# A change to a kernel

A Trainium2 kernel in Tile. Each change is traced through the code before it is run; then its result is given, and at the end why.

## The inputs

From the reference program:

~~~python
D_MODEL = 1024
BATCH = 1
SEQ = 256
DEPTH = 1
D_FF = 2816
HEAD_DIM = 64
NSA_HEADS = 8
NSA_KV_GROUPS = 2
NSA_HPG = NSA_HEADS // NSA_KV_GROUPS
CMP_BLOCK = 32
CMP_STRIDE = 16
CMP_HIDDEN = 256
SEL_BLOCK = 64
SEL_TOP_N = 16
SEL_Q_BLOCK = 64
WINDOW = 512
WIN_Q_BLOCK = 128
FOX_HEADS = 8
FOX_Q_BLOCK = 128
MEM_LEN = 256
MEM_HEADS = 4
MEM_HEAD_DIM = D_MODEL // MEM_HEADS
NUM_BUCKETS = 32
MAX_DISTANCE = 128
RMS_EPS = 1e-6
NEG_INF = -1e30
FORCE_BONUS = 1e4
NSA_Q = NSA_HEADS * HEAD_DIM
NSA_KV = NSA_KV_GROUPS * HEAD_DIM
FOX_W = FOX_HEADS * HEAD_DIM
IN_SPLITS = (NSA_Q, NSA_KV, NSA_KV, NSA_KV, NSA_KV, NSA_KV, NSA_KV, 3 * NSA_HEADS,
             FOX_W, FOX_W, FOX_W, FOX_HEADS, D_MODEL, D_MODEL)
IN_WIDTH = NSA_Q + 6 * NSA_KV + 3 * NSA_HEADS + 3 * FOX_W + FOX_HEADS + 2 * D_MODEL
DEPTH_2 = 2
N_A_LAYERS = DEPTH_2 // 2
N_B_LAYERS = DEPTH_2 - N_A_LAYERS
RWKV_HEADS = D_MODEL // HEAD_DIM
GN_EPS = 64e-5
N_Q_HEADS = D_MODEL // HEAD_DIM
N_KV_HEADS = 2
def setup_inputs(seed=0):
    out = dict(first_inputs(seed))
    for name, value in second_inputs(seed + 1).items():
        if name != "x":
            out[name + "_2"] = value
    return out
def setup_inputs(seed=0):
    import zlib
    import numpy as np
    out = dict(_drawn_inputs(seed))
    spreads = {}
    factors = {'ffn1_norm': 4.266,
     'mix_norm': 4.044,
     'cmp_pos_k': 4.257,
     'mem_q_norm': 8.0,
     'mem_kv_norm': 8.0,
     'ffn2_norm': 5.422,
     'ln_mix_2': 2.677,
     'a_w1_2': 8.0,
     'a_w2_2': 8.0,
     'a_gn_g_2': 5.337,
     'a_gn_b_2': 4.672,
     'kv_norm_2': 8.0,
     'k_gain_2': 8.0,
     'b_q_gain_2': 8.0,
     'b_sinks_2': 45.44}
    for name, (base, spread) in spreads.items():
        noise = np.random.default_rng([zlib.crc32(name.encode()), seed]).standard_normal(out[name].shape)
        drawn = base * np.exp(spread * noise) if base else spread * noise
        out[name] = __import__('jax').numpy.asarray(drawn.astype(out[name].dtype))
    for name, factor in factors.items():
        out[name] = (out[name] * factor).astype(out[name].dtype)
    return out
~~~

## The kernel

This version passes the check below. Parts that the changes do not touch are left out, as marked.

~~~python
import math
from contextlib import ExitStack
import numpy as np
import concourse.bass as bass
import concourse.tile as tile
from concourse import mybir
F32 = mybir.dt.float32
F32R = mybir.dt.float32r
BF = mybir.dt.bfloat16
U8 = mybir.dt.uint8
AF = mybir.ActivationFunctionType
OP = mybir.AluOpType
AX = mybir.AxisListType
P = 128
T = 256
D = 1024
KT = 8
CH = 2048
SUB = 1024
NCHUNK = 204
EPS = 1e-6
AHEAD = 2
SETS = dict(sqrt="sqrt_and_others", silu="silu_and_others", sigm="sigmoid_and_others",
            gelu="gelu_apprx_tanh_and_others", exp="natural_log_exp_and_others")
class Stream:
    def __init__(self, k, ap):
        self.k = k
        self.ap = ap
        self.plan = []
        self.pos = 0
        self.raw = None
        self.split = None
        self.ready = {}
    def start(self, load, use):
        t = self._chunk()
        n = CH // 4
        for i in range(4):
            load(i)
            self.k.nc.sync.dma_start(t[:, n * i:n * i + n], self.ap[0, :, n * i:n * i + n])
        for i in range(4):
            use(i)
            s, o = divmod(n * i, SUB)
            if o == 0:
                self.ready[s] = self._parts(s)
            self._cut(*self.ready[s], t[:, n * i:n * i + n], slice(o, o + n))
    def _parts(self, s):
        return tuple(self.k.wspl.tile([P, SUB], F32R, name=f"w{n}{s}", tag="w" + n) for n in "hl")
    def _cut(self, hi, lo, raw, z):
        self.k.nc.scalar.copy(hi[:, z], raw)
        self.k.nc.vector.tensor_tensor(lo[:, z], raw, hi[:, z], op=OP.subtract)
    def _room(self, w):
        if self.pos % SUB + w > SUB:
            self.pos += SUB - self.pos % SUB
    def _chunk(self):
        c = self.pos // CH
        if self.raw is None or self.raw[0] != c:
            assert c < self.ap.shape[0], "weights array too short"
            t = self.k.wraw.tile([P, CH], F32, name=f"wr{c}", tag="wr")
            if c:
                self.k.nc.sync.dma_start(t, self.ap[c])
            self.raw = (c, t)
        return self.raw[1]
# ... lines 63 to 78 left out
    def fresh(self):
        self.pos += -self.pos % SUB
    def rawblock(self, name, rows, cols, idx=None, p0=0):
        w = sum(n for _, n in cols)
        self._room(w)
        raw = self._chunk()
        o = self.pos % CH
        self.plan.append((self.pos, name, idx, rows if isinstance(rows, list) else [(rows, P)], cols, p0))
        self.pos += w
        return raw[:, o:o + w]
# ... lines 89 to 102 left out
def _offsets(items):
    off, o = {}, 0
    for n, w in items:
        off[n] = (o, w)
        o += w
    return off, o
CONST_ITEMS = [("ident", 128), ("ones", 128), ("mk2", 256), ("tri", 256), ("cmask", 32), ("cval", 1),
               ("reset", 256), ("bones", 128), ("cen", 128), ("smask", 128), ("eye64", 64), ("alibi", 256), ("lmask", 384)]
CONST_OFF, CONST_W = _offsets(CONST_ITEMS)
SETUP_ITEMS = [("ohr", 384), ("flip", 128), ("ohc", 1024)]
SETUP_OFF, SETUP_W = _offsets(SETUP_ITEMS)
VEC_ITEMS = [("ffn1_norm", 8), ("mix_norm", 8), ("mem_q_norm", 8), ("mem_kv_norm", 8), ("ffn2_norm", 8),
# ... lines 115 to 118 left out
VEC_OFF, VEC_W = _offsets(VEC_ITEMS)
NEG = -1e30
def bucket(dist):
    n = np.maximum(dist, 0)
    nf = np.maximum(n, 1).astype(np.float32)
    large = 16 + (np.log(nf / 16) / math.log(8.0) * 16).astype(np.int32)
    return np.where(n < 16, n, np.minimum(large, 31))
# ... lines 126 to 129 left out
    def put(a, off, n, v):
        v = np.asarray(v, np.float32)
        v = v.reshape(v.shape[0], -1)
        a[:v.shape[0], off[n][0]:off[n][0] + v.shape[1]] = v
# ... lines 134 to 160 left out
    sel = np.zeros((8, 8, P), np.float32)
    sel[np.arange(8), np.arange(8)] = 1.0
    return c, s, sel.reshape(8, 8 * P)
def vectors(inp):
    v = np.zeros((P, VEC_W), np.float32)
    def put(n, a):
        v[:a.shape[0], VEC_OFF[n][0]:VEC_OFF[n][0] + a.shape[1]] = a
# ... lines 168 to 187 left out
    put("k_gain", np.tile(np.asarray(inp["k_gain_2"]), 2)[:, None])
    put("q_gain", np.tile(np.asarray(inp["b_q_gain_2"])[0], 2)[:, None])
    put("sinks", np.repeat(np.asarray(inp["b_sinks_2"]), P, 0))
    return v
def loras(inp):
    a = np.concatenate([np.asarray(inp[f"a_{n}1_2"])[0] for n in "wag"], 1)
    b = np.concatenate([np.asarray(inp["a_w2_2"][0]), np.asarray(inp["a_a2_2"][0])], 0)
    return np.ascontiguousarray(a.reshape(KT, P, 288).transpose(1, 0, 2)), b
class K:
    def __init__(self, ctx, tc, a, out):
        self.ctx, self.tc, self.nc, self.a, self.out = ctx, tc, tc.nc, a, out
        e = ctx.enter_context
        self.con = e(tc.tile_pool(name="con", bufs=1))
        self.wraw = e(tc.tile_pool(name="wraw", bufs=3))
        self.wspl = e(tc.tile_pool(name="wspl", bufs=5))
        self.xp = e(tc.tile_pool(name="xp", bufs=2))
        self.W = Stream(self, a["wstream"])
        self.grp = [None, [], None]
        self.uid = 0
    def name(self, s):
        self.uid += 1
        return f"{s}_{self.uid}"
    def psA(self, s="A"):
        return self.ps.tile([P, 512], F32, name=self.name(s), tag="A")
    def psB(self, s="B"):
        return self.ps.tile([P, 512], F32, name=self.name(s), tag="B")
    def act(self, out, in_, func, group, **kw):
        if self.grp[0] != group:
            pre = self.nc.scalar.preload_act_table_set(SETS[group])
            for p in self.grp[1]:
                self.after(pre, p)
            self.grp = [group, [pre], pre]
        i = self.nc.scalar.activation(out, in_, func, **kw)
        self.after(i, self.grp[2])
        self.grp[1].append(i)
        return i
    def after(self, i, p):
        self.tc.add_manual_dep(
            i.ins, p.ins.name,
            mybir.DependencyInfo(mybir.DependencyClass.NoSync, mybir.DependencyReason.DATA),
            reason="order")
    def mm3(self, out, w, x, start, stop):
        wh, wl = w
        xh, xl = x
        i = self.nc.tensor.matmul(out, wh, xh, start=start, stop=False, skip_group_check=True)
        self.nc.tensor.matmul(out, wh, xl, start=False, stop=False, skip_group_check=True)
        self.nc.tensor.matmul(out, wl, xh, start=False, stop=stop, skip_group_check=True)
        return i
    def new_split(self):
        return tuple(self.xp.tile([P, KT, T], F32R, name=self.name("x" + n), tag="x" + n) for n in "hl")
    def split_tiles(self, xs, x, g, ks):
        nc = self.nc
        for k in ks:
            nc.scalar.activation(xs[0][:, k], x[:, k], AF.Copy, scale=g[:, k:k + 1])
            nc.vector.scalar_tensor_tensor(xs[1][:, k], x[:, k], g[:, k:k + 1], xs[0][:, k],
                                           op0=OP.mult, op1=OP.subtract)
    def norm_split(self, x, g):
        xs = self.new_split()
        self.split_tiles(xs, x, g, range(KT))
        return xs
    def stats(self, x, g=None):
        nc = self.nc
        s = self.wk.tile([P, T], F32, name=self.name("ss"), tag="ss", bufs=2)
        for u in range(2):
            sq = self.wk.tile([P, 4, T], F32, name=self.name("sq"), tag="sq", bufs=1)
# ... lines 253 to 258 left out
            d = s if u == 0 else self.wk.tile([P, T], F32, name=self.name("s2"), tag="s2", bufs=1)
# ... lines 260 to 262 left out
    def rstd(self, ss, scale=1.0 / D, out=None, ps=None):
        nc = self.nc
        ps = self.psB("ssb") if ps is None else ps
        nc.tensor.matmul(ps[:, :T], self.ones, ss, start=True, stop=True)
        r = self.wk.tile([P, T], F32, name=self.name("rs"), tag="rs", bufs=2) if out is None else out
        self.act(r, ps[:, :T], AF.Sqrt, "sqrt", scale=scale, bias=self.eps)
        nc.vector.reciprocal(r, r)
        return r
    def ffn(self, x, xs, rs, wg, wu, wd, F, side={}):
        nc, W = self.nc, self.W
        J = F // P
# ... lines 274 to 277 left out
        def down(j, hh, hl):
            for f in range(KT):
                w = W.block(wd, j * P, [(f * P, P)], idx=0)
                o = acc[f // 2][:, f % 2 * T:f % 2 * T + T]
                i = self.mm3(o, w, (hh, hl), start=(j == 0 and f % 2 == 0), stop=j == J - 1)
                if j == 0:
                    if f % 2 == 0:
                        firsts[f // 2] = i
                    else:
                        self.after(i, firsts[f // 2])
        def dense(j):
            gu = self.psB("gu")
            self.dense_2(gu, (wg, wu), [[(j * P, P)]] * 2, xs)
            return gu
        ahead = [dense(j) for j in range(AHEAD)]
        rs = rs()
        for j in range(J):
# ... lines 295 to 299 left out
            z = self.wk.tile([P, 2, T], F32, name=self.name("z"), tag="z")
            nc.vector.tensor_tensor(z, gu.rearrange("p (s t) -> p s t", s=2),
                                    rs[:, None, :].to_broadcast([P, 2, T]), op=OP.mult)
            h = self.wk.tile([P, T], F32, name=self.name("h"), tag="h")
            self.act(h, z[:, 0], AF.Silu, "silu")
            nc.vector.tensor_tensor(h, h, z[:, 1], op=OP.mult)
            hh = self.wk.tile([P, T], F32R, name=self.name("hh"), tag="hh")
            hl = self.wk.tile([P, T], F32R, name=self.name("hl"), tag="hl")
# ... lines 308 to 314 left out
    def col_rstd(self, ss, ps):
        nc = self.nc
        for t in range(2):
            nc.tensor.matmul(ps[:, t:t + 1], ss[:, t * P:t * P + P], self.ones[:, 0:1], start=True, stop=True)
        r = self.con.tile([P, 2], F32, name=self.name("rcol"))
        self.act(r, ps[:, 0:2], AF.Sqrt, "sqrt", scale=1.0 / D, bias=self.eps)
        nc.vector.reciprocal(r, r)
        return r
    def squares(self, x):
        for u in range(0, KT, 4):
            sq = self.wk.tile([P, 4, T], F32, name=self.name("sq"), tag="sq", bufs=1)
            for k in range(0, 4, 2):
                self.nc.scalar.activation(sq[:, k:k + 2], x[:, u + k:u + k + 2], AF.Square)
            for k in range(4):
                yield u + k, sq[:, k]
    def stats_cols(self, x, ps):
# ... lines 331 to 340 left out
        r = self.wk.tile([P, 2], F32, name=self.name("rcol"), tag="rcol", bufs=2)
# ... lines 342 to 344 left out
    def setup(self):
        nc, con = self.nc, self.con
        a = self.a
        self.cst = con.tile([P, CONST_OFF["lmask"][0]], F32, name="cst")
        o = CONST_OFF
        cs = lambda n: self.cst[:, o[n][0]:o[n][0] + o[n][1]]
        self.ident = cs("ident")
        self.ones = cs("ones")
        self.mk2 = cs("mk2")
        self.tri = cs("tri")
        self.cs = cs
        self.eps = con.tile([P, 1], F32, name="eps")
# ... lines 357 to 359 left out
        self.vec = con.tile([P, VEC_W], F32, name="vec")
        self.v = lambda n, k=None: (self.vec[:, VEC_OFF[n][0]:VEC_OFF[n][0] + VEC_OFF[n][1]] if k is None
                                    else self.vec[:, VEC_OFF[n][0] + k:VEC_OFF[n][0] + k + 1])
    def bias_tables(self, sp, pp):
        nc = self.nc
        n0 = SETUP_OFF["ohr"][1]
        st = sp.tile([P, SETUP_W - n0], F32, name="setup")
        nc.sync.dma_start(st, self.a["setup"][:, n0:])
        o = lambda n: st[:, SETUP_OFF[n][0] - n0:SETUP_OFF[n][0] + SETUP_OFF[n][1] - n0]
        tmp = self.wk.tile([P, 4, T], F32, name="sqb", tag="sq", bufs=1).rearrange("p k t -> p (k t)")
# ... lines 370 to 372 left out
        ps = pp.tile([P, 512], F32, name="fps", tag="B")
        nc.tensor.matmul(ps[0:8, 0:384], tbl[0:32, 0:8], ohr, start=True, stop=True)
        nc.vector.tensor_copy(fr, ps[0:8, 0:384])
        scr = self.dr.tile([8, 384], F32, name="fscr")
        nc.sync.dma_start(scr, fr)
        bp = sp.tile([P, 8, T], F32, name="bp", tag="b8")
# ... lines 379 to 382 left out
        self.bias = self.mixp.tile([P, 8, T], F32, name="bias")
        for h in range(0, 8, 2):
            ps = pp.tile([P, 512], F32, name=self.name("bps"), tag="B")
            nc.tensor.matmul(ps, o("flip"), bp[:, h:h + 2], start=True, stop=True)
            nc.vector.tensor_tensor(self.bias[:, h:h + 2], ps.rearrange("p (h t) -> p h t", h=2),
                                    self.mk2[:, None, :].to_broadcast([P, 2, T]), op=OP.add)
        ps = pp.tile([P, 512], F32, name="cps", tag="B")
        ohc = o("ohc").rearrange("p (q t) -> p q t", q=4)
# ... lines 391 to 394 left out
        self.cbias = self.mixp.tile([P, 2, 16, 8], F32, name="cbias")
        nc.vector.tensor_tensor(
            self.cbias, ps[:, 0:256].rearrange("p (t c h) -> p t c h", t=2, c=16),
            self.cs("cmask").rearrange("p (t c) -> p t c", t=2)[:, :, :, None].to_broadcast([P, 2, 16, 8]),
            op=OP.add)
    def dense_f(self, dst_ps, name, cols, xs, idx=0, kt=KT, rows=None):
        xh, xl = xs
        for k in range(kt):
            w = self.W.block(name, rows(k) if rows else k * P, cols, idx=idx)
            self.mm3(dst_ps, w, (xh[:, k], xl[:, k]), k == 0, k == kt - 1)
    def dense_2(self, ps, name, cols2, xs, idx=(0, 0), kt=KT, rows=None):
        xh, xl = xs
        names = name if isinstance(name, tuple) else (name, name)
        for k in range(kt):
            for s in range(2):
                w = self.W.block(names[s], rows(k) if rows else k * P, cols2[s], idx=idx[s])
                i = self.mm3(ps[:, s * T:s * T + T], w, (xh[:, k], xl[:, k]), k + s == 0, k == kt - 1)
                if k + s == 0:
                    first = i
                elif k == 0:
                    self.after(i, first)
    def dense_t(self, ps2, name, cols, xs, idx=0):
        xh, xl = xs
        n = sum(c for _, c in cols)
        for k in range(KT):
            wh, wl = self.W.block(name, k * P, cols, idx=idx)
            for t in range(2):
                o = ps2[t][:, 0:n]
                sl = slice(t * P, t * P + P)
                self.nc.tensor.matmul(o, xh[:, k, sl], wh, start=k == 0, stop=False, skip_group_check=True)
                self.nc.tensor.matmul(o, xh[:, k, sl], wl, start=False, stop=False, skip_group_check=True)
                self.nc.tensor.matmul(o, xl[:, k, sl], wh, start=False, stop=k == KT - 1, skip_group_check=True)
    def softmax(self, S, biases, gate, cmp, sink=None):
        nc, pp = self.nc, self.pp
        E = self.at.tile([P, 2, 384], F32, name=self.name("E"), tag="E")
        mx = self.at.tile([P, 6], F32, name=self.name("mx"), tag="mx")
        for b in range(2):
            nc.vector.tensor_tensor_reduce(
                out=E[:, b, 0:P], in0=S[:, b * 512:b * 512 + P], in1=biases[b][:, P:T], scale=1.0, scalar=-3e38,
                op0=OP.add, op1=OP.max, accum_out=mx[:, 2 * b:2 * b + 1])
            nc.vector.tensor_tensor_reduce(
                out=E[:, b, P:384], in0=S[:, b * 512 + P:b * 512 + 384], in1=biases[b], scale=1.0, scalar=-3e38,
                op0=OP.add, op1=OP.max, accum_out=mx[:, 2 * b + 1:2 * b + 2])
        n = 4
        if cmp is not None:
            n = 6
            Ec = self.at.tile([P, 2, 16], F32, name=self.name("Ec"), tag="Ec")
            for t in range(2):
                nc.vector.tensor_tensor_reduce(
                    out=Ec[:, t, 0:15], in0=S[:, 384 + 16 * t:399 + 16 * t], in1=self.cbias[:, t, 0:15, cmp],
                    scale=1.0, scalar=-3e38, op0=OP.add, op1=OP.max, accum_out=mx[:, 4 + t:5 + t])
        if sink is not None:
            sk = sink[:, :, None].to_broadcast([P, 2, 2])
            m4 = mx[:, 0:4].rearrange("p (b t) -> p b t", b=2)
            nc.vector.tensor_tensor(m4, m4, sk, op=OP.max)
        nm = self.at.tile([P, 6], F32, name=self.name("nm"), tag="nm")
        nc.vector.tensor_scalar(nm[:, 0:n], mx[:, 0:n], -1.0, None, op0=OP.mult)
        sm = self.at.tile([P, 6], F32, name=self.name("sm"), tag="sm")
        regs = []
        for b in range(2):
            regs += [E[:, b, 0:P], E[:, b, P:384]]
        if cmp is not None:
            regs += [Ec[:, 0, 0:15], Ec[:, 1, 0:15]]
        for i, r in enumerate(regs):
            self.act(r, r, AF.Exp, "exp", bias=nm[:, i:i + 1], accum_out=sm[:, i:i + 1])
        if sink is not None:
            es = self.at.tile([P, 2, 2], F32, name=self.name("es"), tag="es")
            nc.vector.tensor_tensor(es, nm[:, 0:4].rearrange("p (b t) -> p b t", b=2), sk, op=OP.add)
            self.act(es, es, AF.Exp, "exp")
            nc.vector.tensor_tensor(sm[:, 0:4], sm[:, 0:4], es.rearrange("p b t -> p (b t)"), op=OP.add)
        rr = self.at.tile([P, 6], F32, name=self.name("rr"), tag="rr")
        nc.vector.reciprocal(rr[:, 0:n], sm[:, 0:n])
        if gate is not None:
            for c0, gv in gate:
                nb_ = gv.shape[1] * gv.shape[2]
                o = rr[:, c0:c0 + nb_].rearrange("p (b t) -> p b t", t=2)
                nc.vector.tensor_tensor(o, o, gv, op=OP.mult)
        for i, r in enumerate(regs):
            nc.vector.tensor_scalar(r, r, rr[:, i:i + 1], None, op0=OP.mult)
        return E, None if cmp is None else Ec
    def weigh(self, E, Ec, vals, vc, O, p0):
        nc, pp = self.nc, self.pp
        cmp = Ec
        PT = pp.tile([P, 1024], F32, name=self.name("PT"), tag="PT", bufs=1)
        for b in range(2):
            for c in range(3):
                nc.tensor.transpose(PT[:, b * 512 + c * P:b * 512 + c * P + P], E[:, b, c * P:c * P + P], self.ident)
        if cmp is not None:
            for t in range(2):
                nc.tensor.transpose(PT[0:15, t * 512 + 384:t * 512 + 512], Ec[:, t, 0:15], self.ident)
        pt = self.at.tile([P, 2, 384], F32, name=self.name("pt"), tag="pt")
        nc.scalar.copy(pt, PT.rearrange("p (b c) -> p b c", b=2)[:, :, 0:384])
        if cmp is not None:
            ptc = self.at.tile([16, 2, P], F32, name=self.name("ptc"), tag="ptc")
            nc.scalar.copy(ptc[0:15], PT[0:15].rearrange("p (b c) -> p b c", b=2)[:, :, 384:512])
        one = p0[0] == p0[1]
        for c, sl in ((0, slice(0, T)), (1, slice(T, 384))):
            for b in range(2):
                nc.tensor.matmul(O[b][p0[b]:p0[b] + 64, c * P:T], vals[b][c], pt[:, b, sl], start=c == 0 and not (one and b),
                                 stop=c == 1 and not (one and (cmp is not None or b == 0)), skip_group_check=True)
        if cmp is not None:
            nc.tensor.matmul(O[0][p0[0]:p0[0] + 64, 0:T], vc, ptc[0:15], start=False, stop=True,
                             skip_group_check=True)
    def pipeline(self, units, depth, order=None):
        n = len(units)
        for i in range(n + depth - 1):
            for s in order or reversed(range(depth)):
                if 0 <= i - s < n:
                    next(units[i - s], None)
    def mixer(self, x, xs):
        nc, W = self.nc, self.W
        mp = self.mixp
        pp = self.pp
        dense = lambda tag="A": pp.tile([P, 512], F32, name=self.name("dn"), tag=tag, bufs=1 if tag in ("S", "PT") else 2)
# ... lines 509 to 511 left out
        ps = dense("O")
        rs = self.rstd(ss, ps=ps)
        rcol = self.col_rstd(ss, ps[:, T:2 * T])
        rsq = mp.tile([P, T], F32, name="rsq")
# ... lines 516 to 519 left out
        for s, nm in ((0, "posk"), (1, "posv")):
            z = self.wk.tile([P, 2, T], F32, name=f"z{nm}", tag="z")[:, :, 0:P]
# ... lines 522 to 526 left out
            fq = self.wk.tile([P, 4, T], F32, name=f"flat{nm}", tag="sq", bufs=1)
# ... lines 528 to 533 left out
            fhl = mp.tile([P, 2, 16, 30], F32R, name=f"fhl{nm}", tag="m4", bufs=6)
# ... lines 535 to 539 left out
        qn = mp.tile([P, 4, T], F32, name="qn", tag="m4", bufs=6)
        ksw = mp.tile([P, 2, T], F32, name="ksw")
        qf = mp.tile([P, 4, T], F32, name="qf", tag="m4", bufs=6)
        kf = mp.tile([P, 4, T], F32, name="kf", tag="m4", bufs=6)
        def pair(dst, cols2, scale, tag="A"):
            ps = dense(tag)
            for s in range(2):
                self.dense_f(ps[:, s * T:s * T + T], "mix_w_in", cols2[s], xs)
            nc.vector.tensor_tensor(dst, ps.rearrange("p (s t) -> p s t", s=2), scale, op=OP.mult)
# ... lines 549 to 551 left out
        ps = dense("PT")
        h1 = self.wk.tile([P, 2, T], F32, name="h1", tag="z")
        first = None
        for s, nm in ((0, "cmp_k"), (1, "cmp_v")):
            for i in range(16):
                wh, wl = W.block(nm + "_w1", i * P, [(0, T)], idx=0)
                fh, fl = flat[s]
                o = ps[0:30, s * T:s * T + T]
                m = nc.tensor.matmul(o, fh[:, i], wh, start=i + s == 0, stop=False, skip_group_check=True)
                if i + s == 0:
                    first = m
                elif i == 0:
                    self.after(m, first)
                nc.tensor.matmul(o, fh[:, i], wl, start=False, stop=False, skip_group_check=True)
                nc.tensor.matmul(o, fl[:, i], wh, start=False, stop=i == 15, skip_group_check=True)
        self.act(h1[0:30], ps[0:30, 0:512].rearrange("p (s t) -> p s t", s=2), AF.Gelu_apprx_tanh, "gelu")
        ps = dense("O")
        for s in range(2):
            for u in range(2):
                nc.tensor.transpose(ps[:, 64 * s + 32 * u:64 * s + 32 * u + 30], h1[0:30, s, u * P:u * P + P], self.ident[0:30, 0:30])
        hid = mp.tile([P, 2, 2, 30], F32, name="hid")
        nc.vector.tensor_copy(hid, ps[:, 0:P].rearrange("p (s u c) -> p s u c", s=2, u=2)[:, :, :, 0:30])
        kcT = mp.tile([P, 16], F32, name="kcT")
        vc = mp.tile([16, 2, 64], F32, name="vc")
# ... lines 576 to 578 left out
        ps = dense("O")
# ... lines 580 to 584 left out
        ps = dense("O")
# ... lines 586 to 590 left out
        vt = mp.tile([P, 2, 288], F32, name="vt")
        vf = mp.tile([P, 2, 512], F32, name="vf", tag="m4", bufs=6)
        ps = [dense("O") for _ in range(2)]
        self.dense_t(ps, "mix_w_in", [(896, P), (1152, P), (1280, 24), (2840, 8)], xs)
        for t in range(2):
            nc.scalar.activation(vt[:, t], ps[t][:, 0:288], AF.Copy, scale=rcol[:, t:t + 1])
        ps = [dense() for _ in range(2)]
        self.dense_t(ps, "mix_w_in", [(2328, 512)], xs)
        for t in range(2):
            nc.scalar.activation(vf[:, t], ps[t], AF.Copy, scale=rcol[:, t:t + 1])
        gs = mp.tile([P, 2, 24], F32, name="gs")
        self.act(gs, vt[:, :, 256:280], AF.Sigmoid, "sigm")
        nc.vector.tensor_scalar(gs[:, 0, 0:8], gs[:, 0, 0:8], self.cs("cval"), None, op0=OP.mult)
        fl = mp.tile([P, 2, 8], F32, name="fl")
        nc.vector.tensor_tensor(fl, vt[:, :, 280:288], self.v("bf")[:, None, :].to_broadcast([P, 2, 8]), op=OP.add)
        fa = mp.tile([P, 2, 8], F32, name="fa")
        nc.scalar.activation(fa, fl, AF.Abs)
        self.act(fa, fa, AF.Exp, "exp", scale=-1.0)
        self.act(fa, fa, AF.Ln, "exp", bias=self.ones[:, 0:1])
        nl = mp.tile([P, 2, 8], F32, name="nl")
        nc.vector.scalar_tensor_tensor(nl, fl, 0.0, fa, op0=OP.min, op1=OP.subtract)
        nc.vector.tensor_scalar(nl, nl, -1.0, None, op0=OP.mult)
        ps = dense()
        nc.tensor.matmul(ps[0:8, 0:T], nl[:, 0], self.tri, start=True, stop=False)
        nc.tensor.matmul(ps[0:8, P:T], nl[:, 1], self.tri[:, 0:P], start=False, stop=True)
        negc = mp.tile([8, T], F32, name="negc")
        nc.vector.tensor_copy(negc, ps[0:8, 0:T])
        for i in range(0, 4, 2):
            pair(qf[:, i:i + 2], [[(1304 + P * j, P)] for j in (i, i + 1)], rsq2)
            pair(kf[:, i:i + 2], [[(1816 + P * j, P)] for j in (i, i + 1)], rs2)
        self.nsa = (qn, ksw, kcT, vc, vt, gs, qf, kf, vf, negc)
        onh = mp.tile([P, 4, T], F32R, name="onh", tag="m4", bufs=6)
        onl = mp.tile([P, 4, T], F32R, name="onl", tag="m4", bufs=6)
        ofh = mp.tile([P, 4, T], F32R, name="ofh", tag="m4", bufs=6)
        ofl = mp.tile([P, 4, T], F32R, name="ofl", tag="m4", bufs=6)
        out = {}
        def nsa(j, g):
            h = g * 4 + j
            q = qn[64 * g:64 * g + 64, j]
            S = pp.tile([P, 1024], F32, name=self.name("S"), tag="S", bufs=1)
            for b in range(2):
                k_ = ksw[64 * g:64 * g + 64, b]
                nc.tensor.matmul(S[:, b * 512:b * 512 + P], q[:, 0:P], k_[:, 0:P], start=True, stop=True)
                nc.tensor.matmul(S[:, b * 512 + P:b * 512 + 384], q[:, P:T], k_, start=True, stop=True)
            for t in range(2):
                nc.tensor.matmul(S[:, 384 + 16 * t:399 + 16 * t], q[:, t * P:t * P + P],
                                 kcT[64 * g:64 * g + 64, 0:15], start=True, stop=True)
            gv = gs.rearrange("p t (b h) -> p b t h", b=3)[:, :, :, h]
            sl = slice(64 * g, 64 * g + 64)
            sw = slice(P + 64 * g, P + 64 * g + 64)
            E, Ec = self.softmax(S, [self.bias[:, h]] * 2, [(0, gv[:, 1:3]), (4, gv[:, 0:1])], h)
            yield
            if g == 0:
                out[j] = pp.tile([P, 512], F32, name=self.name("O"), tag="O")
            O = out[j]
            self.weigh(E, Ec, [(vt[:, 0, sl], vt[:, 1, sl]), (vt[:, 0, sw], vt[:, 1, sw])], vc[0:15, g], [O, O],
                       [64 * g, 64 * g])
            if g == 1:
                nc.scalar.copy(onh[:, j], O[:, 0:T])
                nc.vector.tensor_tensor(onl[:, j], O[:, 0:T], onh[:, j], op=OP.subtract)
        def fox(i):
            S = pp.tile([P, 1024], F32, name=self.name("S"), tag="S", bufs=1)
            vals = []
            for u in range(2):
                h = 2 * i + u
                q = qf[64 * u:64 * u + 64, i]
                k_ = kf[64 * u:64 * u + 64, i]
                o = u * 512
                sel = self.ident[0:8, h:h + 1].to_broadcast([8, P])
                nc.tensor.matmul(S[:, o:o + P], q[:, 0:P], k_[:, 0:P], start=True, stop=False)
                nc.tensor.matmul(S[:, o:o + P], sel, negc[:, 0:P], start=False, stop=True)
                nc.tensor.matmul(S[:, o + P:o + 384], q[:, P:T], k_, start=True, stop=False)
                nc.tensor.matmul(S[:, o + P:o + 384], sel, negc, start=False, stop=True)
                vals.append((vf[:, 0, 64 * h:64 * h + 64], vf[:, 1, 64 * h:64 * h + 64]))
            E, _ = self.softmax(S, [self.mk2] * 2, None, None)
            yield
            O = pp.tile([P, 512], F32, name=self.name("O"), tag="O")
            self.weigh(E, None, vals, None, [O, O], [0, 64])
            nc.scalar.copy(ofh[:, i], O[:, 0:T])
            nc.vector.tensor_tensor(ofl[:, i], O[:, 0:T], ofh[:, i], op=OP.subtract)
        self.pipeline([nsa(j, g) for j in range(4) for g in range(2)] + [fox(i) for i in range(4)], 2)
        return rs, (onh, onl), (ofh, ofl)
    def gates(self, xs, rs):
        nc = self.nc
        zg = [self.xp.tile([P, KT, T], F32, name="zga", tag="xh"), self.xp.tile([P, KT, T], F32, name="zgb", tag="xl")]
        for i in range(0, KT, 2):
            for s in range(2):
                ps = self.pp.tile([P, 512], F32, name=self.name("dn"), tag="A")
                for u in range(2):
                    self.dense_f(ps[:, u * T:u * T + T], "mix_w_in", [(2848 + D * s + P * (i + u), P)], xs)
                nc.vector.tensor_tensor(zg[s][:, i:i + 2], ps.rearrange("p (s t) -> p s t", s=2),
                                        rs[:, None, :].to_broadcast([P, 2, T]), op=OP.mult)
        return zg
    def memkv(self, ms, mrs, mcol):
        nc = self.nc
        kT = self.memp.tile([P, KT, T], F32, name="mkT")
        vm = self.memp.tile([P, 2, D], F32, name="mv")
        for i in range(0, KT, 2):
            ps = self.pp.tile([P, 512], F32, name=self.name("dn"), tag="A")
            for s in range(2):
                self.dense_f(ps[:, s * T:s * T + T], "mem_w_kv", [((i + s) * P, P)], ms)
            nc.vector.tensor_tensor(kT[:, i:i + 2], ps.rearrange("p (s t) -> p s t", s=2),
                                    mrs[:, None, :].to_broadcast([P, 2, T]), op=OP.mult)
        for c in range(2):
            ps = [self.pp.tile([P, 512], F32, name=self.name("dn"), tag="A") for _ in range(2)]
            self.dense_t(ps, "mem_w_kv", [(D + 512 * c, 512)], ms)
            for t in range(2):
                nc.scalar.activation(vm[:, t, 512 * c:512 * c + 512], ps[t], AF.Copy, scale=mcol[:, t:t + 1])
        return kT, vm
    def accum_out(self, acc, j, J, name, hh, hl, firsts, idx=0, rows=None, fs=range(KT)):
        for f in fs:
            w = self.W.block(name, j * P if rows is None else rows, [(f * P, P)], idx=idx)
            o = acc[f // 2][:, f % 2 * T:f % 2 * T + T]
            i = self.mm3(o, w, (hh, hl), start=(j == 0 and f % 2 == 0), stop=j == J - 1)
            if j == 0:
                if f % 2 == 0:
                    firsts[f // 2] = i
                else:
                    self.after(i, firsts[f // 2])
    def residual(self, acc, x, scale):
        for b in range(len(acc)):
            if acc[b] is None:
                continue
            xx = x[:, 2 * b:2 * b + 2]
            self.nc.vector.scalar_tensor_tensor(
                xx, acc[b].rearrange("p (s t) -> p s t", s=2), scale, xx, op0=OP.mult, op1=OP.add)
        return x
    def mixer_out(self, x, zg, on, of):
# ... lines 719 to 725 left out
        for f in range(KT):
# ... lines 727 to 730 left out
            z = self.wk.tile([P, 2, T], F32, name=self.name("z"), tag="z")
            for s in range(2):
                nc.vector.tensor_tensor(z[:, s], ps[:, s * T:s * T + T], zg[s][:, f], op=OP.mult)
            y = self.wk.tile([P, T], F32, name=self.name("h"), tag="h")
# ... lines 735 to 741 left out
    def split(self, h):
        nc = self.nc
        hh = self.wk.tile([P, T], F32R, name=self.name("hh"), tag="hh")
        hl = self.wk.tile([P, T], F32R, name=self.name("hl"), tag="hl")
        nc.scalar.copy(hh, h)
        nc.vector.tensor_tensor(hl, h, hh, op=OP.subtract)
        return hh, hl
    def mem_attention(self, x, xs, kT, vm):
# ... lines 750 to 753 left out
        bank = lambda t: self.ps.tile([P, 512], F32, name=self.name(t), tag="m" + t, bufs=1)
        def unit(m):
            ps = bank("q")
            self.dense_2(ps, "mem_w_q", [[((2 * m + s) * P, P)] for s in range(2)], xs)
            if m == 0:
                r = self.stats_cols(x, bank("O"))
                for i, c in enumerate((0.0625, -0.0625)):
                    rc.append(self.wk.tile([P, 2], F32, name=f"mrc{i}", tag=f"mrc{i}", bufs=1))
                    nc.vector.tensor_scalar(rc[i], r, c, None, op0=OP.mult)
            q = self.at.tile([P, 2, T], F32, name=self.name("mq"), tag="mq")
            nc.scalar.copy(q, ps.rearrange("p (s t) -> p s t", s=2))
            yield
            S = bank("S")
# ... lines 767 to 770 left out
            mx = self.at.tile([P, 2], F32, name=self.name("mm"), tag="mm")
            nc.vector.tensor_reduce(mx, S.rearrange("p (t m) -> p t m", t=2), axis=AX.X, op=OP.max)
            nc.vector.tensor_tensor(mx, mx, rc[1], op=OP.mult)
            sm = self.at.tile([P, 2], F32, name=self.name("ms"), tag="ms")
            E = self.at.tile([P, 2, T], F32, name=self.name("mE"), tag="mE")
# ... lines 776 to 782 left out
            PT = bank("P")
# ... lines 784 to 786 left out
            pt = self.at.tile([P, 2, T], F32, name=self.name("mpt"), tag="mpt")
            nc.scalar.copy(pt, PT.rearrange("p (s t) -> p s t", s=2))
            O = bank("O")
# ... lines 790 to 793 left out
            oh = self.at.tile([P, 2, T], F32R, name=self.name("moh"), tag="moh")
            ol = self.at.tile([P, 2, T], F32R, name=self.name("mol"), tag="mol")
# ... lines 796 to 802 left out
    def first(self, ctx):
        nc, tc = self.nc, self.tc
        a = self.a
        self.dr = ctx.enter_context(tc.tile_pool(name="dr", bufs=1, space=bass.MemoryType.DRAM))
        wctx = ExitStack()
        self.wk = wctx.enter_context(self.wkphase())
        self.setup()
        x = self.xp.tile([P, KT, T], F32, name="x0", tag="x", bufs=1)
# ... lines 811 to 817 left out
        self.memp = memctx.enter_context(tc.tile_pool(name="memp", reuse_waits="tile", bufs=1))
        self.mixp = e(tc.tile_pool(name="mixp", reuse_waits="tile", bufs=1))
        with tc.tile_pool(name="psf", reuse_waits="tile", bufs=4, space=bass.MemoryType.PSUM) as self.ps:
            with tc.tile_pool(name="sp", reuse_waits="tile", bufs=1) as sp:
                mem = sp.tile([P, KT, T], F32, name="mem", tag="b8")
                got = []
                def rs():
                    nc.sync.dma_start(self.cst, a["consts"][:, 0:CONST_OFF["lmask"][0]])
                    return self.rstd(self.stats(x))
                def mstats():
                    mss = self.stats(mem)
                    ps = self.psB("mst")
                    got.append(self.rstd(mss, ps=ps))
                    got.append(self.col_rstd(mss, ps[:, T:2 * T]))
                def split():
                    got.append(self.norm_split(mem, self.v("mem_kv_norm")))
# ... lines 834 to 838 left out
        with tc.tile_pool(name="at", reuse_waits="tile", bufs=2) as self.at:
            with tc.tile_pool(name="psm", reuse_waits="tile", bufs=2, space=bass.MemoryType.PSUM) as self.pp:
# ... lines 841 to 847 left out
        with self.psum("psf5", 4) as self.ps:
            with tc.tile_pool(name="at2", reuse_waits="tile", bufs=2) as self.at:
# ... lines 850 to 856 left out
    def wkphase(self):
        return self.tc.tile_pool(name=self.name("wk"), bufs=3, reuse_waits="tile")
    def psum(self, name, bufs):
        return self.tc.tile_pool(name=name, bufs=bufs, space=bass.MemoryType.PSUM, reuse_waits="tile")
    def rwkv(self, x):
# ... lines 862 to 864 left out
        rp = e(tc.tile_pool(name="rp", bufs=1, reuse_waits="tile"))
        self.lmask = rp.tile([P, 6, 64], U8, name="lmask")
        sT = rp.tile([P, KT, T], F32, name="sT")
        aT = rp.tile([P, KT, T], F32, name="aT")
        vs = [rp.tile([P, KT, T], F32R, name="xv" + n) for n in "hl"]
        sg = [rp.tile([P, T], F32R, name=n) for n in ("sgh", "sgl")] + [rp.tile([64, T], F32R, name="sg2")]
        self.bof = rp.tile([P, P], F32R, name="bof")
        nc.scalar.copy(self.bof, self.cs("bones"))
        pp = self.pp = e(self.psum("psl", 1))
        bank = lambda n, tag: pp.tile([P, 512], F32, name=self.name(n), tag=tag, bufs=2 if tag == "C" else 1)
        def newsplit(n):
            return (self.xp.tile([P, KT, T], F32R, name=n + "h", tag="xh"),
                    self.xp.tile([P, KT, T], F32R, name=n + "l", tag="xl"))
        def put(s, k, m):
            nc.scalar.copy(s[0][:, k], m)
            nc.vector.tensor_tensor(s[1][:, k], m, s[0][:, k], op=OP.subtract)
        with ExitStack() as c1:
            pa = c1.enter_context(tc.tile_pool(name="pa", bufs=1, reuse_waits="tile"))
            self.wk = c1.enter_context(self.wkphase())
            lm = self.wk.tile([P, 6, 64], F32, name="lmf", tag="sq", bufs=1)
            nc.scalar.dma_start(lm, self.a["consts"][:, CONST_OFF["lmask"][0]:CONST_W].rearrange("p (l t) -> p l t", l=6))
            nc.vector.tensor_scalar(self.lmask, lm, 0.5, None, op0=OP.is_gt)
            lora = pa.tile([P, 2, KT, 288], F32, name="lora")
# ... lines 888 to 893 left out
            loraB = pa.tile([P, D], F32, name="loraB")
            nc.scalar.dma_start(loraB, self.a["lorab"])
            h = pa.tile([P, KT, T + 1], F32, name="hsh")
            nc.vector.memset(h[:, :, 0:1], 0.0)
            gf = v("final_norm")
            g2 = pa.tile([P, KT], F32, name="gfm")
            nc.vector.tensor_tensor(g2, gf, v("ln_mix0"), op=OP.mult)
            gg = pa.tile([P, KT], F32, name="gge")
            nc.vector.tensor_tensor(gg, gf, gf, op=OP.mult)
            nc.vector.tensor_scalar(gg, gg, EPS, None, op0=OP.add)
            eps2 = pa.tile([P, 1], F32, name="eps2")
            nc.vector.memset(eps2, EPS * EPS)
            ps = bank("nst", "G")
            for k in range(KT):
                sq = self.wk.tile([P, T], F32, name=self.name("sqk"), tag="xx")
                nc.vector.scalar_tensor_tensor(sq, x[:, k], gg[:, k:k + 1], x[:, k], op0=OP.mult, op1=OP.mult)
                nc.tensor.matmul(ps[:, 0:T], self.ones, sq, start=k == 0, stop=k == KT - 1)
            r2 = self.wk.tile([P, T], F32, name="r2", tag="rs")
# ... lines 912 to 916 left out
            for u in range(2):
                sq = self.wk.tile([P, 4, T], F32, name=self.name("sq"), tag="sq", bufs=1)
# ... lines 919 to 922 left out
            r1 = self.wk.tile([P, T], F32, name="r1", tag="rs")
# ... lines 924 to 931 left out
            xx = pa.tile([P, KT, T], F32, name="xx")
            ks, rs_ = newsplit("xk"), newsplit("xr")
            for s, i in ((ks, 1), (rs_, 0), (vs, 2)):
                for k in range(KT):
                    if s is ks:
                        nc.vector.tensor_tensor(xx[:, k], h[:, k, 0:T], h[:, k, 1:T + 1], op=OP.subtract)
                    m = self.wk.tile([P, T], F32, name=self.name("xm"), tag="xm")
# ... lines 939 to 941 left out
            la = self.wk.tile([P, 2, 288], F32, name="la", tag="sq", bufs=1)
# ... lines 943 to 946 left out
            wat = pa.tile([P, T], F32, name="wat")
# ... lines 948 to 956 left out
            lo = self.wk.tile([P, T], F32, name="sg2l", tag="xm")[0:32]
# ... lines 958 to 968 left out
        with ExitStack() as c2:
            self.lp = c2.enter_context(tc.tile_pool(name="lp", bufs=2, reuse_waits="tile"))
# ... lines 971 to 981 left out
    def rwkv_pair(self, p, ks, rs_, vs, sT, aT, sg):
        nc, v, lp, pp = self.nc, self.v, self.lp, self.pp
        C, NC = 64, 4
# ... lines 985 to 987 left out
        ld = lambda n, sh=(NC, C), tag=None: lp.tile([P, *sh], F32, name=self.name(n), tag=tag or n, bufs=bufs.get(n, 1))
        c4 = lambda a: a.rearrange("p (c t) -> p c t", c=NC)
        HS = [slice(0, 64), slice(64, 128)]
        s = sT[:, p]
        a = aT[:, p]
        def dense(n, xs, i):
            ps = pp.tile([P, 512], F32, name=self.name("kr"), tag="D", bufs=1)
            self.dense_f(ps[:, 0:T], "a_w_rkv_2", [(p * P, P)], xs, idx=(0, i))
            t = ld(n)
            nc.scalar.copy(t, c4(ps[:, 0:T]))
            return t
        def headsum(o, z):
            zh = lp.tile([P, T], F32R, name=self.name("zh"), tag="zh", bufs=1)
            zl = lp.tile([P, T], F32R, name=self.name("zl"), tag="zl", bufs=1)
            nc.scalar.copy(c4(zh), z)
            nc.vector.tensor_tensor(c4(zl), z, c4(zh), op=OP.subtract)
            nc.tensor.matmul(o, self.bof, zh, start=True, stop=False)
            nc.tensor.matmul(o, self.bof, zl, start=False, stop=True)
# ... lines 1006 to 1022 left out
        nc.scalar.activation(sq, kp, AF.Square, scale=v("k_k", p))
        kkr = ld("kkr")
        nc.scalar.activation(kkr, kp, AF.Copy, scale=v("k_k", p))
        ssb = pp.tile([P, 512], F32, name=self.name("ssb"), tag="A", bufs=1)
# ... lines 1027 to 1033 left out
        AR = ld("AR", (NC, 2, C))
        BK = ld("BK", (NC, 3, C))
# ... lines 1036 to 1050 left out
        SM = []
        tb = [pp.tile([P, 512], F32, name=self.name("tb"), tag="C", bufs=2) for u in range(2)]
# ... lines 1053 to 1058 left out
        sc = [pp.tile([P, 512], F32, name=self.name("sc"), tag="C", bufs=2) for u in range(2)]
# ... lines 1060 to 1068 left out
        XT, X = ld("XT"), ld("X", tag=f"X{p % 2}")
# ... lines 1070 to 1074 left out
        for lev in range(1, 5):
            iv = pp.tile([P, 512], F32, name=self.name("iv"), tag=f"I{p % 2}", bufs=1)
# ... lines 1077 to 1079 left out
            U = ld("U", tag=f"U{p % 2}")
# ... lines 1081 to 1086 left out
        iv = pp.tile([P, 512], F32, name=self.name("iv"), tag=f"I{p % 2}", bufs=1)
        U = ld("U", tag=f"U{p % 2}")
# ... lines 1089 to 1097 left out
        UV = ld("UV", (2, NC, C))
        vv = pp.tile([P, 512], F32, name=self.name("vT"), tag="A", bufs=1)
# ... lines 1100 to 1106 left out
        ssb = pp.tile([P, 512], F32, name=self.name("ssb"), tag="A", bufs=1)
# ... lines 1108 to 1111 left out
        yy = pp.tile([P, 512], F32, name=self.name("yy"), tag="Q", bufs=1)
        mv = pp.tile([P, 512], F32, name=self.name("mv"), tag=f"I{p % 2}", bufs=1)
# ... lines 1114 to 1120 left out
        S, last = None, None
        for c in range(NC):
# ... lines 1123 to 1149 left out
            S = Sn
# ... lines 1151 to 1153 left out
        gn = pp.tile([P, 512], F32, name=self.name("gn"), tag="G", bufs=1)
# ... lines 1155 to 1171 left out
    def mlp(self, x, xs, rs, i):
        nc, W = self.nc, self.W
        J = 32
# ... lines 1175 to 1178 left out
        def dense(j):
            ps = self.psB("m1")
            self.dense_2(ps, "mlp_w1_2", [[((j + s) * P, P)] for s in range(2)], xs, idx=(i, i))
            return ps
        ahead = [dense(j) for j in range(0, 2 * AHEAD, 2)]
        rs = rs()
        for j in range(0, J, 2):
# ... lines 1186 to 1188 left out
            z = self.wk.tile([P, 2, T], F32, name=self.name("z"), tag="z")
# ... lines 1190 to 1192 left out
            hh = self.wk.tile([P, 2, T], F32R, name=self.name("hh2"), tag="hh2", bufs=2)
            hl = self.wk.tile([P, 2, T], F32R, name=self.name("hl2"), tag="hl2", bufs=2)
# ... lines 1195 to 1203 left out
    def headnorm(self, dst, ps, pm, ev, gain):
        nc = self.nc
        sq = self.at.tile([P, T], F32, name=self.name("hs"), tag="hs")
        nc.scalar.activation(sq, ps, AF.Square)
        nc.tensor.matmul(pm, self.cs("bones"), sq, start=True, stop=True)
        nc.vector.scalar_tensor_tensor(sq, pm, 1.0 / 64, ev, op0=OP.mult, op1=OP.add)
        self.act(sq, sq, AF.Ln, "exp")
        self.act(sq, sq, AF.Exp, "exp", scale=-0.5)
        nc.vector.scalar_tensor_tensor(dst, ps, gain, sq, op0=OP.mult, op1=OP.mult)
    def swa(self, x, xkv):
# ... lines 1214 to 1216 left out
        kT = pool.tile([P, T], F32, name="swk")
        vt = pool.tile([P, 2, P], F32, name="swv")
        oh = pool.tile([P, KT, T], F32R, name="soh")
        ol = pool.tile([P, KT, T], F32R, name="sol")
        ps = pp.tile([P, 512], F32, name="swkp", tag="A")
        self.dense_2(ps, "w_kv_2", [[(s * P, P)] for s in range(2)], xkv, idx=(None, None))
        st = pp.tile([P, 512], F32, name="swst", tag="O")
        ev = pool.tile([P, T], F32, name="swev")
        with self.wkphase() as self.wk:
# ... lines 1226 to 1229 left out
            vT = self.at.tile([P, T], F32, name="swvT", tag="hq", bufs=1)
            nc.scalar.copy(vT, ps[:, T:2 * T])
        self.headnorm(kT, ps[:, 0:T], st[:, T:2 * T], ev, v("k_gain"))
        ps = pp.tile([P, 512], F32, name="swvt", tag="O")
        rc = pool.tile([P, 2], F32, name="swrc")
# ... lines 1235 to 1243 left out
        def unit(j):
            ps = pp.tile([P, 512], F32, name=self.name("swq"), tag="A")
            first = self.dense_f(ps[:, 0:T], "b_wq_2", rows(j), xq)
            q = self.at.tile([P, T], F32, name=self.name("swqn"), tag="swqn")
            self.headnorm(q, ps[:, 0:T], ps[:, T:2 * T], ev, self.q_gain)
            al = self.at.tile([P, 2, T], F32, name=self.name("al"), tag="al")
# ... lines 1250 to 1252 left out
            S = pp.tile([P, 1024], F32, name=self.name("S"), tag="S", bufs=1)
# ... lines 1254 to 1260 left out
            E, _ = self.softmax(S, [al[:, 0], al[:, 1]], None, None, sink=sinks[:, j])
            yield
            O = pp.tile([P, 512], F32, name=self.name("O"), tag="O")
# ... lines 1264 to 1267 left out
        for b in range(0, 4, 2):
            acc = [None] * b + [pp.tile([P, 512], F32, name=self.name("swo"), tag="AO"[b // 2]) for _ in range(2)]
# ... lines 1270 to 1274 left out
    def second(self, x):
        nc, tc, v = self.nc, self.tc, self.v
        self.gneps = self.con.tile([P, 1], F32, name="gneps")
        nc.vector.memset(self.gneps, 64e-5)
        self.k_a1 = self.con.tile([P, KT], F32, name="k_a1")
        nc.vector.tensor_scalar(self.k_a1, v("k_a"), -1.0, 1.0, op0=OP.mult, op1=OP.add)
        self.q_gain = self.con.tile([P, 1], F32, name="q_gain")
# ... lines 1282 to 1284 left out
        self.sw = sctx.enter_context(tc.tile_pool(name="sw", bufs=1, reuse_waits="tile"))
# ... lines 1286 to 1289 left out
        with self.psum("pss", 2) as self.pp, tc.tile_pool(name="at3", bufs=2, reuse_waits="tile") as self.at:
# ... lines 1291 to 1297 left out
def body(tc, aps, out):
    with ExitStack() as ctx:
        k = K(ctx, tc, aps, out)
        k.second(k.first(ctx))
    return k.W.plan
def kernel(**inputs):
# ... lines 1304 to 1307 left out
    consts, setup, _ = shape_constants()
# ... lines 1309 to 1314 left out
    aps = {n: nc.dram_tensor(n, list(s), F32, kind="ExternalInput").ap() for n, s in shapes.items()}
    out = nc.dram_tensor("out_0_dram", [P, KT, T], F32, kind="ExternalOutput").ap()
# ... lines 1317 to 1323 left out
~~~

## The check

Each version is built for the chip and then run in the instruction-level simulator with its race detector on. The run must end, and the outputs must be finite and agree with the reference within bounds. A version can fail by a data race, a semaphore race, a deadlock, NaN or inf, wrong values, a read of memory that it has not written, or a refusal by the build. The simulator fills memory that was never written with NaN and refuses most reads of bytes that still belong to an earlier tile. Tile gives a tile its slot at its first write; tiles of one tag take their slots in the order in which the code first writes them, while other ready work may be reordered; a deadlock over slots is found when the kernel is built. The race detector takes semaphore waits and drains, with what follows from them, as order. Queue order serves between TensorE's matmuls and transposes, except in the row-tile case below; on another engine it does not order a compute instruction's write after an earlier compute instruction's read, whatever the distance. It also counts as data races, when nothing orders them, two engines on one PSUM bank and 32-partition quadrant, reads included; two matmuls from different row tiles of one tiling mode into one bank and quadrant; and two Pool instructions in which different Q7 cores both read or both write the same 16 partitions, the cores being counted from each operand's start partition. A wait on an engine's compute instruction covers its earlier compute instructions. Most reads of SBUF or PSUM bytes last written under another tensor's name are refused, padding included.

## Change 1, to the kernel above

~~~diff
--- before.py
+++ after.py
@@ -424,7 +424,7 @@
                 self.nc.tensor.matmul(o, xh[:, k, sl], wh, start=k == 0, stop=False, skip_group_check=True)
                 self.nc.tensor.matmul(o, xh[:, k, sl], wl, start=False, stop=False, skip_group_check=True)
                 self.nc.tensor.matmul(o, xl[:, k, sl], wh, start=False, stop=k == KT - 1, skip_group_check=True)
-    def softmax(self, S, biases, gate, cmp, sink=None):
+    def softmax(self, S, biases, gate, cmp, sink=None, t1=P):
         nc, pp = self.nc, self.pp
         E = self.at.tile([P, 2, 384], F32, name=self.name("E"), tag="E")
         mx = self.at.tile([P, 6], F32, name=self.name("mx"), tag="mx")
@@ -433,7 +433,7 @@
                 out=E[:, b, 0:P], in0=S[:, b * 512:b * 512 + P], in1=biases[b][:, P:T], scale=1.0, scalar=-3e38,
                 op0=OP.add, op1=OP.max, accum_out=mx[:, 2 * b:2 * b + 1])
             nc.vector.tensor_tensor_reduce(
-                out=E[:, b, P:384], in0=S[:, b * 512 + P:b * 512 + 384], in1=biases[b], scale=1.0, scalar=-3e38,
+                out=E[:, b, P:384], in0=S[:, b * 512 + t1:b * 512 + t1 + T], in1=biases[b], scale=1.0, scalar=-3e38,
                 op0=OP.add, op1=OP.max, accum_out=mx[:, 2 * b + 1:2 * b + 2])
         n = 4
         if cmp is not None:
@@ -613,8 +613,14 @@
         ps = dense()
         nc.tensor.matmul(ps[0:8, 0:T], nl[:, 0], self.tri, start=True, stop=False)
         nc.tensor.matmul(ps[0:8, P:T], nl[:, 1], self.tri[:, 0:P], start=False, stop=True)
-        negc = mp.tile([8, T], F32, name="negc")
-        nc.vector.tensor_copy(negc, ps[0:8, 0:T])
+        negc = mp.tile([40, T], F32R, name="negc")
+        nc.scalar.activation(negc, self.tri[0:40], AF.Copy, scale=0.0)
+        nc.scalar.copy(negc[0:8], ps[0:8, 0:T])
+        nlo = self.wk.tile([P, T], F32, name="nlo", tag="h")
+        nc.vector.tensor_tensor(nlo[0:8], ps[0:8, 0:T], negc[0:8], op=OP.subtract)
+        nc.scalar.copy(negc[32:40], nlo[0:8])
+        sel2 = mp.tile([40, 8], F32R, name="sel2")
+        nc.vector.tensor_tensor(sel2, self.ident[0:40, 0:8], self.ident[0:40, 32:40], op=OP.add)
         for i in range(0, 4, 2):
             pair(qf[:, i:i + 2], [[(1304 + P * j, P)] for j in (i, i + 1)], rsq2)
             pair(kf[:, i:i + 2], [[(1816 + P * j, P)] for j in (i, i + 1)], rs2)
@@ -656,13 +662,12 @@
                 q = qf[64 * u:64 * u + 64, i]
                 k_ = kf[64 * u:64 * u + 64, i]
                 o = u * 512
-                sel = self.ident[0:8, h:h + 1].to_broadcast([8, P])
-                nc.tensor.matmul(S[:, o:o + P], q[:, 0:P], k_[:, 0:P], start=True, stop=False)
-                nc.tensor.matmul(S[:, o:o + P], sel, negc[:, 0:P], start=False, stop=True)
-                nc.tensor.matmul(S[:, o + P:o + 384], q[:, P:T], k_, start=True, stop=False)
-                nc.tensor.matmul(S[:, o + P:o + 384], sel, negc, start=False, stop=True)
+                nc.tensor.matmul(S[:, o:o + 512], sel2[:, h:h + 1].to_broadcast([40, P]),
+                                 negc[:, None, :].to_broadcast([40, 2, T]), start=True, stop=False, skip_group_check=True)
+                nc.tensor.matmul(S[:, o:o + P], q[:, 0:P], k_[:, 0:P], start=False, stop=True, skip_group_check=True)
+                nc.tensor.matmul(S[:, o + T:o + 512], q[:, P:T], k_, start=False, stop=True, skip_group_check=True)
                 vals.append((vf[:, 0, 64 * h:64 * h + 64], vf[:, 1, 64 * h:64 * h + 64]))
-            E, _ = self.softmax(S, [self.mk2] * 2, None, None)
+            E, _ = self.softmax(S, [self.mk2] * 2, None, None, t1=T)
             yield
             O = pp.tile([P, 512], F32, name=self.name("O"), tag="O")
             self.weigh(E, None, vals, None, [O, O], [0, 64])
~~~

### Trace

1. The diff, hunk by hunk.
- Hunk 1: `softmax` gains `t1=P`.
- Hunk 2: the second reduce reads `S[:, b*512+t1 : b*512+t1+T]`.
- Hunk 3: `negc` becomes `[40, T]` F32R in `mixp`, written by three ScalarE instructions. New `nlo` (pool `wk`, tag "h"), new `sel2` `[40, 8]` F32R. Bank `ps` (tag "A") is now read by ScalarE and VectorE.
- Hunk 4: `fox` issues three matmuls per bank of `S` instead of four, with a new order, new columns and new flags. It calls `softmax` with `t1=T`.

2. Hunks 1 and 2. With `t1=P` the slice is 128:384, the old one, so `nsa` and `swa` read as before. With `t1=T`, b=0 reads 256:512 and b=1 reads 768:1024. Each is 256 wide, like `E[:, b, P:384]` and `mk2`, and ends at the edge of its bank.

3. Is every byte of `negc` written under its name? `activation(negc, self.tri[0:40], AF.Copy, scale=0.0)` writes partitions 0 to 39, 256 columns. `tri` is 256 wide, is part of `cst`, and is finite because it already feeds matmuls, so the result is 0. Rows 0:8 are then overwritten by `copy(negc[0:8], ps[0:8, 0:T])`, and rows 32:40 by `copy(negc[32:40], nlo[0:8])`. Rows 8 to 31 stay zero. Tile tracks these write-after-write pairs on one tile.

4. The low part. `nlo[0:8] = ps[0:8, 0:T] - negc[0:8]` has one PSUM input and one SBUF input, both from partition 0. It follows the ScalarE copy by its read of `negc[0:8]`, so the two engines never read the bank together. Only `nlo[0:8]` is written and only `nlo[0:8]` is read.

5. Slot of `nlo`. Tag "h" in `wk` (bufs=3) has the same `[P, T]` F32 shape as its other users. Earlier "h" tiles belong to `ffn` and are consumed there; the next printed one is `y` in `mixer_out`. The last reader of `nlo` needs only the chain of step 4, so no cycle over slots forms.

6. The shifted copy reads partitions 0:8 and writes 32:40 on ScalarE. The Trainium skill's page "SBUF — State Buffer" states that each operand has its own start address and the instruction one channel count. The starts are 0 and 32, both quadrant starts, with 8 channels. Whether the builder limits this on ScalarE, the Trainium skill does not say; this stays a small risk of refusal.

7. `sel2[p, h] = ident[p, h] + ident[p, 32+h]` is 1 at p=h and p=32+h, otherwise 0. Both SBUF inputs start at partition 0, so they share a quadrant. The bias matmul gives `negc[h] + negc[32+h]`, hi plus lo, on all 128 output partitions. The moving operand `[40, 2, T]` has 512 columns, exactly one bank. Both operands are F32R and were written as F32R. Growth in SBUF is 32 bytes for `sel2`, since `negc` keeps 1 KiB per partition.

8. Accumulation, u=0 (o=0). Matmul A, `start=True`, writes 0:512, clearing the bank's bits and then setting all 512 columns in four quadrants. Matmul B, `start=False`, adds `q[:, 0:P]·k_[:, 0:P]` on 0:128, onto `negc[0:128]`. Matmul C adds `q[:, P:T]·k_` on 256:512, onto `negc[0:256]`. These equal the old sums. Columns 128:256 hold bias only, and the reduces read 0:128 and 256:512. For u=1 (o=512) the same holds on 512:640 and 768:1024. B and C overlap A's bytes, so Tile keeps them after A in the queue. Trips i=0, 2 and 3 differ only in h = 2i+u, up to 7, inside `sel2`'s 8 columns. The values hold.

9. Row tiles, new code. The row position of a matmul follows the start partition of its operands (the Trainium skill, "TensorE: Matmul & The Clock Gate").
- A has K=40 from partition 0. That exceeds a 32-row strip, so it occupies the 64-row tile at row 0.
- For u=0, B and C have K=64 from partition 0 (`qf[0:64, i]`), the same row tile as A. Queue order serves.
- For u=1, B and C take `qf[64:128, i]` and `kf[64:128, i]`, K=64 from partition 64, the 64-row tile at row 64. A still reads `sel2` and `negc` from partition 0.

So in bank 1 of `S` (columns 512:1024), A from row tile 0 and B from row tile 64 write the same bank and all four quadrants, both with 128 output partitions.

10. Why did the old pairing not count? The old bias matmul had K=8 (`ident[0:8, ...]`, `negc` of 8 rows), which fits a 32-row tile, while q·k ran as a 64-row tile. Those are different tiling modes, and the check counts only different row tiles of one mode. Raising K from 8 to 40 moves the bias matmul into the 64-row mode of q·k. In `nsa`, all matmuls into one `S` share `64*g`, so that case never mixes tiles.

11. Does anything order A and B for u=1? They are adjacent TensorE instructions in one tile `S`. Tile gives two TensorE instructions queue order only, and the check says queue order does not serve across row tiles. B's inputs `qf` and `kf` were written by `pair` before the pipeline, so a wait on them does not follow from A's completion. No other engine's instruction lies between A and B. The Trainium skill's page "PSUM — Partial Sum Buffer" states that different row tiles of one tiling mode writing one bank and quadrant collide, and that software must synchronise them. The pair A, B is unordered, first at `fox(0)`, u=1, and again at i=1, 2, 3; A and C likewise.

12. One doubt remains. A uses F32R operands and B uses F32. Whether an F32R matmul of K=40 is run in a full-array mode instead of the 64-row mode, the Trainium skill does not say; it mentions only a forced column group for float32r. On the printed shapes, A and B fall in the same mode.

13. Removed waits. The old `tensor_copy` into `negc` made the old bias matmuls wait on VectorE. Now A waits on ScalarE for `negc` and VectorE for `sel2`. A is the first writer of each bank, so it takes the slot wait for `S` (bufs=1) after the previous softmax's reduces.

14. Weighing. Values, slots and written bytes close in steps 2 to 8. A refusal at step 6, or over the broadcast F32R operands, would come first but rests on no stated rule. The conflict of steps 9 to 11 is present on every schedule, since no wait exists between `matmul(S[:, o:o + 512], sel2...)` and `matmul(S[:, o:o + P], q...)` at o=512. The forecast is a data race on the second bank of `S` in `fox(0)`, with a pass possible only if step 12's doubt falls the other way.

Verdict before the run: it fails with a data race (chance of passing: 22 in 100).

### Result

The version failed with a data race.

~~~text
PsumBankConflict: PSUM bank conflict (core 0): PE WRITE(S_247_3681) and the earlier PE WRITE(S_247_3681) both use PSUM bank 7, partitions 0-31, and nothing orders them: the earlier instruction is PE instruction #2453 and engine PE is only synchronized with PE instructions through #2422. PSUM collision: two Tensor Engine matmuls from different row tiles (stationary operands at SBUF partitions 0 and 64, tiling mode 64x128) write the same PSUM bank quadrant (partitions 0-127 and 0-127) without ordering. The PE array runs different row tiles of one tiling mode concurrently; on trn2 this is NRT error 1004 (PSUM_COLLISION) at 4 or more fp32 columns per matmul and silently wrong sums at 1-2 columns.
Prior Instruction I-3685 :  PE Matmult out=[dt.float32@S_247_3681_set+512:[[1024, 128], [1, 512]]] in=[dt.float32r@negc_2993_set:[[256, 40], [0, 2], [1, 256]], dt.float32r@sel2_2999_set+1:[[8, 40], [0, 128]]] start_tensor_calc=True stop_tensor_calc=False tile_size=(64, 128) tile_position=(0, 0) 
Current Instruction I-3686 :  PE Matmult out=[dt.float32@S_247_3681_set+512:[[1024, 128], [1, 128]]] in=[dt.float32@kf_2492_set+65536:[[1024, 64], [1, 128]], dt.float32@qf_2491_set+65536:[[1024, 64], [1, 128]]] start_tensor_calc=False stop_tensor_calc=True tile_size=(64, 128) tile_position=(64, 0) 
~~~

## Trying a fix

Steps 9 to 11 found it: I-3685 is A, K=40 at `tile_position=(0, 0)`; I-3686 is B at (64, 0); both run in mode 64x128 and write bank 7 of `S`. For u=1 the repair must supply `sel2` and `negc` from partition 64.

~~~diff
--- before.py
+++ after.py
@@ -614,12 +614,15 @@
         nc.tensor.matmul(ps[0:8, 0:T], nl[:, 0], self.tri, start=True, stop=False)
         nc.tensor.matmul(ps[0:8, P:T], nl[:, 1], self.tri[:, 0:P], start=False, stop=True)
-        negc = mp.tile([40, T], F32R, name="negc")
-        nc.scalar.activation(negc, self.tri[0:40], AF.Copy, scale=0.0)
+        negc = mp.tile([104, T], F32R, name="negc")
+        nc.scalar.activation(negc[0:40], self.tri[0:40], AF.Copy, scale=0.0)
         nc.scalar.copy(negc[0:8], ps[0:8, 0:T])
         nlo = self.wk.tile([P, T], F32, name="nlo", tag="h")
         nc.vector.tensor_tensor(nlo[0:8], ps[0:8, 0:T], negc[0:8], op=OP.subtract)
         nc.scalar.copy(negc[32:40], nlo[0:8])
-        sel2 = mp.tile([40, 8], F32R, name="sel2")
-        nc.vector.tensor_tensor(sel2, self.ident[0:40, 0:8], self.ident[0:40, 32:40], op=OP.add)
+        nc.scalar.copy(negc[64:104], negc[0:40])
+        sel2 = mp.tile([104, 8], F32R, name="sel2")
+        for r in (0, 64):
+            nc.vector.tensor_tensor(sel2[r:r + 40], self.ident[r:r + 40, r:r + 8],
+                                    self.ident[r:r + 40, r + 32:r + 40], op=OP.add)
         for i in range(0, 4, 2):
             pair(qf[:, i:i + 2], [[(1304 + P * j, P)] for j in (i, i + 1)], rsq2)
@@ -663,6 +666,7 @@
                 k_ = kf[64 * u:64 * u + 64, i]
                 o = u * 512
-                nc.tensor.matmul(S[:, o:o + 512], sel2[:, h:h + 1].to_broadcast([40, P]),
-                                 negc[:, None, :].to_broadcast([40, 2, T]), start=True, stop=False, skip_group_check=True)
+                r = 64 * u
+                nc.tensor.matmul(S[:, o:o + 512], sel2[r:r + 40, h:h + 1].to_broadcast([40, P]),
+                                 negc[r:r + 40, None, :].to_broadcast([40, 2, T]), start=True, stop=False, skip_group_check=True)
                 nc.tensor.matmul(S[:, o:o + P], q[:, 0:P], k_[:, 0:P], start=False, stop=True, skip_group_check=True)
                 nc.tensor.matmul(S[:, o + T:o + 512], q[:, P:T], k_, start=False, stop=True, skip_group_check=True)
~~~

For u=1 the bias matmul now starts at partition 64, as `qf` and `kf` do, so each bank of `S` sees one row tile and queue order serves. Rows 64:104 are copied whole from rows 0:40; rows 40:64 are never read. More partitions cost no bytes per partition. The remaining risks are the 40-partition operands at start 64 and a fault in `fox` that the race hid, such as a rounding bound; both look small. Chance of passing: 87 in 100.

The patched version passed the check.

The run confirms that the patched version builds, races nowhere and agrees with the reference; it was not run on a chip. The patch cures the fault and adds no wait between the matmuls; it costs one more ScalarE copy and one more VectorE add, and gives up no part of the change. "must supply `sel2` and `negc` from partition 64" is too strong: a real wait would also serve. No printed place shows the same slip.

## Why change 1 failed

The rule comes from the check's text: two matmuls from different row tiles of one tiling mode must not write one PSUM bank and quadrant unordered. The Trainium skill's page "PSUM — Partial Sum Buffer" agrees and reports error 1004 at 4 or more fp32 columns, so a chip raises it too. Before the change the bias matmul had 8 rows, likely another tiling mode; no message shows its tile size.

The trace in hindsight. Steps 9 and 11 decided it and hold; the `+1` offset on `sel2` in the message matches h=1, `fox(0)`.

Settled by the failing run: step 12 (the F32R matmul ran as 64x128), step 6 (the shifted copy built) and step 14's doubt over the broadcast F32R operands (they built).

Step 10's 32-row tile for K=8 was an inference that no message prints. Step 3's finite `tri` and step 5's earlier "h" tiles rested partly on left-out lines. Step 8's values were not compared with the reference in the failing run, which stopped at the race; the patched version keeps that column layout and those flags, and passes. Step 8's claim that the trips "differ only in h" is false: `i` also picks the slices of `qf` and `kf`, and the step leaves out i=1. Neither slip touches the column layout. The runs showed no second fault.

To carry over. When a change alters the row count, the start partition or the output's place of a matmul that shares a PSUM bank with neighbouring matmuls, work out the tile size and row position of each, for every value of the loop index. Same mode with different row positions in one bank and quadrant needs a wait or an explicit drain, one common row tile, different tiling modes, or outputs moved to different banks or quadrants.
